# Rank-ordering handshake between TensorE and VectorE (expert ids and slot positions) in the MoE routing prologue

A Trainium2 kernel in raw Bass, reviewed for correctness before it was run.

## The reference

~~~python
import math
import jax, jax.numpy as jnp
from jax import lax
import numpy as np
D_MODEL = 1024
BATCH = 1
SEQ = 256
DEPTH = 1
HEAD_DIM = 64
SB_HEADS = 8
SB_WIDTH = SB_HEADS * HEAD_DIM
RG_BLOCKS = 4
RG_BLOCK_DIM = 64
RG_WIDTH = RG_BLOCKS * RG_BLOCK_DIM
CA_HEADS = 4
CA_WIDTH = CA_HEADS * HEAD_DIM
D_MIX = SB_WIDTH + RG_WIDTH + CA_WIDTH
D_IN = 3 * SB_WIDTH + 2 * RG_WIDTH + CA_WIDTH
IN_SPLITS = (SB_WIDTH, 2 * SB_WIDTH, 3 * SB_WIDTH, 3 * SB_WIDTH + RG_WIDTH, 3 * SB_WIDTH + 2 * RG_WIDTH)
MEM_LEN = 256
CONV_WIDTH = 4
LRU_C = 8.0
SB_BLOCK = 128
N_EXPERTS = 64
TOP_K = 8
N_GROUPS = 8
TOPK_GROUPS = 4
D_EXPERT = 256
D_SHARED = 256
ROUTED_SCALE = 2.5
RMS_EPS = 1e-6
kernel_name = 'hybrid_stickbreak_rglru_memxattn_moe'
def rms_norm(x, g):
    xf = x.astype(jnp.float32)
    y = xf * lax.rsqrt(jnp.mean(xf * xf, axis=-1, keepdims=True) + RMS_EPS)
    return (y * g.astype(jnp.float32)).astype(x.dtype)
def split_heads(t, n_heads):
    b, s, _ = t.shape
    return t.reshape(b, s, n_heads, HEAD_DIM).transpose(0, 2, 1, 3)
def merge_heads(t):
    b, n, s, d = t.shape
    return t.transpose(0, 2, 1, 3).reshape(b, s, n * d)
def stick_breaking_attention(q, k, v):
    b, h, s, d = q.shape
    n_blocks = s // SB_BLOCK
    scale = 1.0 / math.sqrt(d)
    kf = k.astype(jnp.float32)
    vf = v.astype(jnp.float32)
    q_blocks = q.reshape(b, h, n_blocks, SB_BLOCK, d).transpose(2, 0, 1, 3, 4)
    key_pos = jnp.arange(s)
    def one_block(args):
        q_blk, blk = args
        z = jnp.einsum('bhqd,bhkd->bhqk', q_blk.astype(jnp.float32), kf) * scale
        query_pos = blk * SB_BLOCK + jnp.arange(SB_BLOCK)
        strict = key_pos[None, :] < query_pos[:, None]
        log_beta = jax.nn.log_sigmoid(z)
        log_not = jnp.where(strict, jax.nn.log_sigmoid(-z), 0.0)
        between = lax.cumsum(log_not, axis=3, reverse=True) - log_not
        w = jnp.where(strict, jnp.exp(log_beta + between), 0.0)
        return jnp.einsum('bhqk,bhkd->bhqd', w, vf)
    out = lax.map(one_block, (q_blocks, jnp.arange(n_blocks)))
    return out.transpose(1, 2, 0, 3, 4).reshape(b, h, s, d).astype(q.dtype)
def causal_depthwise_conv(x, w, bias):
    s = x.shape[1]
    xp = jnp.pad(x, ((0, 0), (CONV_WIDTH - 1, 0), (0, 0)))
    out = bias
    for tap in range(CONV_WIDTH):
        out = out + w[tap] * xp[:, tap:tap + s]
    return out
def rg_lru(x, w_rgate, b_rgate, w_igate, b_igate, lru_lambda):
    bsz, s, c = x.shape
    xf = x.astype(jnp.float32)
    xb = xf.reshape(bsz, s, RG_BLOCKS, RG_BLOCK_DIM)
    r = jax.nn.sigmoid(jnp.einsum('bsnc,ncd->bsnd', xb, w_rgate.astype(jnp.float32)).reshape(bsz, s, c)
                       + b_rgate.astype(jnp.float32))
    i = jax.nn.sigmoid(jnp.einsum('bsnc,ncd->bsnd', xb, w_igate.astype(jnp.float32)).reshape(bsz, s, c)
                       + b_igate.astype(jnp.float32))
    log_a = -LRU_C * r * jax.nn.softplus(-lru_lambda.astype(jnp.float32))
    a = jnp.exp(log_a)
    u = jnp.sqrt(-jnp.expm1(2.0 * log_a)) * (i * xf)
    def combine(left, right):
        a_l, h_l = left
        a_r, h_r = right
        return a_l * a_r, a_r * h_l + h_r
    _, h = lax.associative_scan(combine, (a, u), axis=1)
    return h
def memory_cross_attention(q, mem, norm_mem_g, w_mem_kv, q_norm_g, k_norm_g):
    mem_n = rms_norm(mem, norm_mem_g)
    k, v = jnp.split(mem_n @ w_mem_kv, 2, axis=-1)
    qh = rms_norm(split_heads(q, CA_HEADS), q_norm_g)
    kh = rms_norm(split_heads(k, CA_HEADS), k_norm_g)
    vh = split_heads(v, CA_HEADS)
    z = jnp.einsum('bhsd,bhmd->bhsm', qh.astype(jnp.float32), kh.astype(jnp.float32)) / math.sqrt(HEAD_DIM)
    p = jax.nn.softmax(z, axis=-1)
    o = jnp.einsum('bhsm,bhmd->bhsd', p, vh.astype(jnp.float32))
    return merge_heads(o).astype(q.dtype)
def hybrid_mixer(x, mem, norm_mix_g, norm_mem_g, w_in, conv_w, conv_b, w_rgate, b_rgate, w_igate,
                 b_igate, lru_lambda, w_mem_kv, q_norm_g, k_norm_g, g_out_sb, g_out_rg, g_out_ca, w_out):
    h = rms_norm(x, norm_mix_g)
    proj = h @ w_in
    q_sb, k_sb, v_sb, x_rg, gate_rg, q_ca = jnp.split(proj, IN_SPLITS, axis=-1)
    o_sb = merge_heads(stick_breaking_attention(split_heads(q_sb, SB_HEADS), split_heads(k_sb, SB_HEADS),
                                                split_heads(v_sb, SB_HEADS)))
    xc = causal_depthwise_conv(x_rg, conv_w, conv_b)
    hr = rg_lru(xc, w_rgate, b_rgate, w_igate, b_igate, lru_lambda)
    o_rg = (jax.nn.gelu(gate_rg.astype(jnp.float32)) * hr).astype(x.dtype)
    o_ca = memory_cross_attention(q_ca, mem, norm_mem_g, w_mem_kv, q_norm_g, k_norm_g)
    y = jnp.concatenate([rms_norm(o_sb, g_out_sb), rms_norm(o_rg, g_out_rg), rms_norm(o_ca, g_out_ca)], axis=-1)
    return y @ w_out
def moe_ffn(xn, w_router, router_bias, w_gate_e, w_up_e, w_down_e, w_gate_sh, w_up_sh, w_down_sh):
    bsz, s, d = xn.shape
    t = xn.reshape(bsz * s, d)
    n_tok = t.shape[0]
    scores = jax.nn.sigmoid(t.astype(jnp.float32) @ w_router.astype(jnp.float32))
    choice = scores + router_bias.astype(jnp.float32)
    grp = choice.reshape(n_tok, N_GROUPS, N_EXPERTS // N_GROUPS)
    grp_score = lax.top_k(grp, 2)[0].sum(axis=-1)
    _, gidx = lax.top_k(grp_score, TOPK_GROUPS)
    gmask = jax.nn.one_hot(gidx, N_GROUPS, dtype=jnp.float32).sum(axis=1) > 0
    emask = jnp.repeat(gmask, N_EXPERTS // N_GROUPS, axis=1)
    _, eidx = lax.top_k(jnp.where(emask, choice, -jnp.inf), TOP_K)
    w = jnp.take_along_axis(scores, eidx, axis=1)
    w = w / (w.sum(axis=-1, keepdims=True) + 1e-20) * ROUTED_SCALE
    rows = jnp.arange(n_tok)[:, None]
    gates = jnp.zeros((n_tok, N_EXPERTS), jnp.float32).at[rows, eidx].set(w)
    def add_expert(acc, params):
        wg, wu, wd, g = params
        hid = jax.nn.silu(t @ wg) * (t @ wu)
        return acc + g[:, None] * (hid @ wd).astype(jnp.float32), None
    routed, _ = lax.scan(add_expert, jnp.zeros((n_tok, d), jnp.float32),
                         (w_gate_e, w_up_e, w_down_e, gates.T))
    shared = (jax.nn.silu(t @ w_gate_sh) * (t @ w_up_sh)) @ w_down_sh
    return (routed + shared.astype(jnp.float32)).reshape(bsz, s, d).astype(xn.dtype)
def setup_inputs(seed: int = 0) -> dict:
    key = jax.random.key(seed)
    ks = jax.random.split(key, 28)
    f = jnp.float32
    L = DEPTH
    def nrm(k, shape, fan_in):
        return jax.random.normal(k, shape, f) * fan_in ** -0.5
    def gain(k, shape):
        return 1.0 + 0.02 * jax.random.normal(k, shape, f)
    def small(k, shape):
        return 0.02 * jax.random.normal(k, shape, f)
    u = jax.random.uniform(ks[11], (L, RG_WIDTH), f, 0.9, 0.999)
    a0 = u ** (1.0 / LRU_C)
    lru_lambda = jnp.log(a0) - jnp.log1p(-a0)
    return {
        'x': jax.random.normal(ks[0], (BATCH, SEQ, D_MODEL), f),
        'mem': jax.random.normal(ks[1], (BATCH, MEM_LEN, D_MODEL), f),
        'norm_mix_g': gain(ks[2], (L, D_MODEL)),
        'norm_mem_g': gain(ks[3], (L, D_MODEL)),
        'w_in': nrm(ks[4], (L, D_MODEL, D_IN), D_MODEL),
        'conv_w': nrm(ks[5], (L, CONV_WIDTH, RG_WIDTH), CONV_WIDTH),
        'conv_b': small(ks[6], (L, RG_WIDTH)),
        'w_rgate': nrm(ks[7], (L, RG_BLOCKS, RG_BLOCK_DIM, RG_BLOCK_DIM), RG_BLOCK_DIM),
        'b_rgate': small(ks[8], (L, RG_WIDTH)),
        'w_igate': nrm(ks[9], (L, RG_BLOCKS, RG_BLOCK_DIM, RG_BLOCK_DIM), RG_BLOCK_DIM),
        'b_igate': small(ks[10], (L, RG_WIDTH)),
        'lru_lambda': lru_lambda,
        'w_mem_kv': nrm(ks[12], (L, D_MODEL, 2 * CA_WIDTH), D_MODEL),
        'q_norm_g': gain(ks[13], (L, HEAD_DIM)),
        'k_norm_g': gain(ks[14], (L, HEAD_DIM)),
        'g_out_sb': gain(ks[15], (L, SB_WIDTH)),
        'g_out_rg': gain(ks[16], (L, RG_WIDTH)),
        'g_out_ca': gain(ks[17], (L, CA_WIDTH)),
        'w_out': nrm(ks[18], (L, D_MIX, D_MODEL), D_MIX),
        'norm_ffn_g': gain(ks[19], (L, D_MODEL)),
        'w_router': nrm(ks[20], (L, D_MODEL, N_EXPERTS), D_MODEL),
        'router_bias': 0.01 * jax.random.normal(ks[21], (L, N_EXPERTS), f),
        'w_gate_e': nrm(ks[22], (L, N_EXPERTS, D_MODEL, D_EXPERT), D_MODEL),
        'w_up_e': nrm(ks[23], (L, N_EXPERTS, D_MODEL, D_EXPERT), D_MODEL),
        'w_down_e': nrm(ks[24], (L, N_EXPERTS, D_EXPERT, D_MODEL), D_EXPERT),
        'w_gate_sh': nrm(ks[25], (L, D_MODEL, D_SHARED), D_MODEL),
        'w_up_sh': nrm(ks[26], (L, D_MODEL, D_SHARED), D_MODEL),
        'w_down_sh': nrm(ks[27], (L, D_SHARED, D_MODEL), D_SHARED),
    }
def reference(x, mem, norm_mix_g, norm_mem_g, w_in, conv_w, conv_b, w_rgate, b_rgate, w_igate, b_igate,
              lru_lambda, w_mem_kv, q_norm_g, k_norm_g, g_out_sb, g_out_rg, g_out_ca, w_out, norm_ffn_g,
              w_router, router_bias, w_gate_e, w_up_e, w_down_e, w_gate_sh, w_up_sh, w_down_sh):
    for layer in range(DEPTH):
        x = x + hybrid_mixer(x, mem, norm_mix_g[layer], norm_mem_g[layer], w_in[layer], conv_w[layer],
                             conv_b[layer], w_rgate[layer], b_rgate[layer], w_igate[layer], b_igate[layer],
                             lru_lambda[layer], w_mem_kv[layer], q_norm_g[layer], k_norm_g[layer],
                             g_out_sb[layer], g_out_rg[layer], g_out_ca[layer], w_out[layer])
        x = x + moe_ffn(rms_norm(x, norm_ffn_g[layer]), w_router[layer], router_bias[layer], w_gate_e[layer],
                        w_up_e[layer], w_down_e[layer], w_gate_sh[layer], w_up_sh[layer], w_down_sh[layer])
    return x
_drawn_inputs = setup_inputs
def setup_inputs(seed=0):
    import zlib
    import numpy as np
    out = dict(_drawn_inputs(seed))
    spreads = {}
    factors = {'b_rgate': 3.591, 'b_igate': 2.779}
    for name, (base, spread) in spreads.items():
        noise = np.random.default_rng([zlib.crc32(name.encode()), seed]).standard_normal(out[name].shape)
        drawn = base * np.exp(spread * noise) if base else spread * noise
        out[name] = __import__('jax').numpy.asarray(drawn.astype(out[name].dtype))
    for name, factor in factors.items():
        out[name] = (out[name] * factor).astype(out[name].dtype)
    return out
~~~

## The kernel before

This version passed the check below.

Parts that the change does not touch are left out, as marked.

~~~python
import concourse.bass as bass
from concourse import mybir
from contextlib import ExitStack
def hybrid_decoder_layer(
    nc: bass.Bass,
    x, x_t, mem, mem_t, vec_t, w_qk, w_v, w_rest, w_mem, wg_t, w_out, w_router, router_bias,
    w_gate_e, w_up_e, w_down_e, w_gate_sh, w_up_sh, w_down_sh, out,
):
    F32, F32R, BF16, I32 = mybir.dt.float32, mybir.dt.float32r, mybir.dt.bfloat16, mybir.dt.int32
    ALU = mybir.AluOpType
    ACT = mybir.ActivationFunctionType
    AX = mybir.AxisListType
    P = 128
    _, SEQ, D = x.shape
    NT = SEQ // P
    KD = D // P
    HD = 64
    SB, RG, CA = 512, 256, 256
    SB_HEADS, CA_HEADS = SB // HD, CA // HD
    NE, GROUPS, DE = w_router.shape[2], 8, w_gate_e.shape[3]
    EG = NE // GROUPS
    KH = DE // P
    SLOTS = 64
    FIXED, HALF, TABLE = 6, 30, 8
    STEPS, SHARED_AT = KD // 2, 18
    EPS = 1e-6
    HUGE = 3.0e38
    SCALE = HD ** -0.5
    CELLS = 18
    WARM_UP = 4
# ... lines 31 to 51 left out
    NG, NV = len(groups), len(rank_of)
# ... lines 53 to 71 left out
    KB = 1024
# ... lines 73 to 128 left out
    NZ = 3 * P
# ... lines 130 to 166 left out
    gate_T = rt("gate_T", [NE, SEQ])
    posv = rt("posv", [P, NT, NV])
    gatesv = rt("gatesv", [P, NT, NV, 2], F32R)
    perm = rt("perm", [NE, NV])
    ids = rt("ids", [1, NV], I32)
    assert rt.offset <= o_O + 12 * KB + 2080 + 6 * KB
    rt = Space(o_O + 12 * KB + 2080 + 8 * KB)
# ... lines 174 to 176 left out
    S = [rt(f"S{b}", [P, SEQ], F32R) for b in range(2)]
# ... lines 178 to 185 left out
    vec = r("vec", [P, 50])
    rank_row = at("rank_row", r.offset, [NE, NV])
    key = at("key", r.offset + 4 * NE, [NE, NE])
    above = at("above", r.offset + 8 * NE, [NE, NE])
# ... lines 190 to 218 left out
    MIX, MEM, GOUT, CW, CB, BR, BI, LAM, QN, KN, GF = 0, 8, 16, 24, 32, 34, 36, 38, 40, 41, 42
    with ExitStack() as ctx:
        ps = ctx.enter_context(nc.psum_tensor("ps", [P, 8, 512], F32))
        U, T, Y, ACC = 0, 1, (2, 3), (4, 5, 6, 7)
        (
# ... lines 224 to 228 left out
            x2T_dve, split_act, rt_ps, score_act, route_dve, count_ps, cnt_dve,
            pick_dve, order_pool, perm_dve, perm_ps, ids_dve, gateT_ps, gateT_act, gatev_ps, split_dve, gather_ps, xg_act, xg_dve, gu_ps,
            sg_act, h_dve, hT_ps, hTs_dve, pt_ps, S_act, gslot_dve, y_ps, yhi_act, ylo_dve,
            ov_pick_dve, ov_gather_ps, ov_xg_act, ov_xg_dve, ov_pt_ps, ov_S_act, ov_gslot_dve, ov_gu_ps,
# ... lines 233 to 235 left out
        ) = [ctx.enter_context(nc.semaphore(name)) for name in """
# ... lines 237 to 240 left out
            score_act route_dve count_ps cnt_dve
            pick_dve order_pool perm_dve perm_ps ids_dve gateT_ps gateT_act gatev_ps split_dve gather_ps xg_act xg_dve gu_ps sg_act h_dve hT_ps hTs_dve pt_ps S_act gslot_dve y_ps             yhi_act ylo_dve ov_pick_dve ov_gather_ps ov_xg_act ov_xg_dve ov_pt_ps ov_S_act
            ov_gslot_dve ov_gu_ps ov_sg_act ov_h_dve ov_hT_ps ov_hTs_dve ov_y_ps ov_yhi_act ov_ylo_dve
            item_dve room_dve caps_dve item_ps extra_dve last_ps out_act out_dve stored tail_loaded residual_ps act_chain dve_chain pool_chain rg_dve ca_ss_dve
            ca_rt_act ca_rs_dve gates_dve ahi_act alo_dve whi_act wlo_dve yg_act ysum_pool g_rt_act
        """.split()]
        wA_loaded = [ctx.enter_context(nc.semaphore(f"wA_loaded{n}")) for n in range(8)]
        wR_loaded = [ctx.enter_context(nc.semaphore(f"wR_loaded{g}")) for g in range(3)]
        cell_loaded = [ctx.enter_context(nc.semaphore(f"cell_loaded{i}")) for i in range(CELLS)]
# ... lines 250 to 265 left out
        SUMS = (26, 33, 34)
        projections = [(g, t, half) for gs, ts in (((0,), (0, 1)), ((1, 2), (0,)), ((1, 2), (1,)))
                       for g in gs for t in ts for half in range(2)]
        ACT_K, DVE_K = [0, 1, 4, 5], [2, 3, 6, 7]
# ... lines 270 to 300 left out
        def _(sp):
# ... lines 302 to 355 left out
            for part, e in loads[CELLS:]:
                if e > FIXED and part == "gate" and e == min(g.experts[0] for g in groups if e in g.experts):
                    sp.wait_ge(ids_dve, 1)
                    n = next(g.n for g in groups if e in g.experts)
                    first, chosen = e, [nc.sync.value_load(ids[0:1, e + i - FIXED - 1:e + i - FIXED], min_val=0, max_val=NE - 1)
# ... lines 361 to 397 left out
        def _(pool):
# ... lines 399 to 447 left out
            at_v = 0
            while at_v < NV:
                n = 1
                while at_v + n < NV and rank_of[at_v + n] == rank_of[at_v] + n:
                    n += 1
                count_up(rank_row[:, at_v:at_v + n], n, rank_of[at_v], 1, 0)
# ... lines 454 to 666 left out
        def _(dve):
# ... lines 668 to 897 left out
                nc.vector.tensor_tensor(xn2T[:, 4 * half:4 * half + 4, t * P:(t + 1) * P],
                                        ps[:, 2 * t + half, :].rearrange("p (k q) -> p k q", k=4),
                                        vec[:, c:c + 4].unsqueeze(2).to_broadcast([P, 4, P]), ALU.mult).then_inc(x2T_dve, 1)
            def low_part(t):
                dve.wait_ge(split_act, t + 1)
                nc.vector.scalar_tensor_tensor(xlo[:, t].rearrange("p k q -> p (k q)"), x1[:, t, :], stat[:, 2 + t:3 + t],
                                               xhi[:, t].rearrange("p k q -> p (k q)").bitcast(F32), ALU.mult,
                                               ALU.subtract).then_inc(split_dve, 1)
            def route():
                def for_both_tiles(op):
                    for t in range(NT):
                        op(t).then_inc(dve_chain, 1)
                    chain[0] += NT
                    dve.wait_ge(dve_chain, chain[0])
                dve.wait_ge(score_act, NT)
                link(nc.vector.tensor_tensor(choice[:], score[:], rbias[:].unsqueeze(1).to_broadcast([P, NT, NE]), ALU.add))
                for g in range(GROUPS):
                    for t in range(NT):
                        nc.vector.max(top8[:, t, g, :], choice[:, t, g * EG:(g + 1) * EG]).then_inc(dve_chain, 1)
                chain[0] += GROUPS * NT
                dve.wait_ge(dve_chain, chain[0])
                link(nc.vector.tensor_tensor(grp[:, :, 0:GROUPS], top8[:, :, :, 0], top8[:, :, :, 1], ALU.add))
                for_both_tiles(lambda t: nc.vector.max(gtop[:, t, :], grp[:, t, :]))
                for_both_tiles(lambda t: nc.vector.match_replace(grep[:, t, :], gtop[:, t, :], grp[:, t, :], -HUGE))
                link(nc.vector.tensor_tensor(grep[:, :, 0:GROUPS], grep[:, :, 0:GROUPS], grp[:, :, 0:GROUPS], ALU.is_equal))
                for_both_tiles(lambda t: nc.vector.scalar_tensor_tensor(
                    cand[:, t, :].rearrange("p (g e) -> p g e", g=GROUPS),
                    grep[:, t, 0:GROUPS].unsqueeze(2).to_broadcast([P, GROUPS, EG]), -HUGE,
                    choice[:, t, :].rearrange("p (g e) -> p g e", g=GROUPS), ALU.mult, ALU.add))
                for_both_tiles(lambda t: nc.vector.max(gtop[:, t, :], cand[:, t, :]))
                for_both_tiles(lambda t: nc.vector.match_replace(repl[:, t, :], gtop[:, t, :], cand[:, t, :], HUGE))
                nc.vector.tensor_scalar(picked[:], repl[:], HUGE, None, ALU.is_equal).then_inc(route_dve, 1)
            x1_mean(0)
            residual(8)
            x1_rstd(0)
            residual(9)
            residual(10)
            residual(11)
            evac_x2T(0, 0)
            evac_x2T(0, 1)
            x1_mean(1)
            evac_x2T(1, 0)
            x1_rstd(1)
            evac_x2T(1, 1)
            low_part(0)
            dve.wait_ge(rb_loaded, 16)
            dve.wait_ge(consts, 3)
            link(nc.vector.memset(grp[:, :, 12:16], -HUGE))
            route()
            dve.wait_ge(route_dve, 1)
            link(nc.vector.tensor_scalar(repl[:], repl[:], HUGE, None, ALU.is_equal))
            low_part(1)
            dve.wait_ge(count_ps, 1)
            link(nc.vector.scalar_tensor_tensor(posm[:], ps[:, T, 0:NT * NE].rearrange("p (t e) -> p t e", t=NT), 1.0,
                                                repl[:], ALU.add, ALU.mult))
            def build_pick(c):
                for column, v, width, n, tile in pick_parts[c]:
                    if tile == 0:
                        link(nc.vector.tensor_copy(one_gate[:, 0:1], ones[:, 0:1]))
                        link(nc.vector.tensor_scalar(one_gate[:, 1:2], ones[:, 0:1], 0.0, None, ALU.mult))
                    for t in range(NT):
                        if tile is not None:
                            nc.vector.tensor_scalar(pick[c % 2][:, t, column:column + P], ident[:], float(t == tile), None,
                                                    ALU.mult).then_inc(pick_dve, 1)
                            continue
                        src = posm[:, t, v:v + n] if v < FIXED else posv[:, t, v - FIXED:v - FIXED + n]
                        nc.vector.tensor_tensor(
                            pick[c % 2][:, t, column:column + n * width].rearrange("p (e s) -> p e s", s=width),
                            iota1[:, 0:width].unsqueeze(1).to_broadcast([P, n, width]),
                            src.unsqueeze(2).to_broadcast([P, n, width]), ALU.is_equal).then_inc(pick_dve, 1)
            build_pick(0)
            dve.wait_ge(order_pool, 1)
            CNT, CNT_COL = NT * NE, 3 * NE + SEQ
            nc.vector.tensor_scalar(pos_T[:], ps[0:NE, T, 3 * NE:3 * NE + SEQ], 513.0, None, ALU.add).then_inc(perm_dve, 1)
            nc.vector.tensor_copy(cnt[:], ps[:, T, CNT:CNT + NE]).then_inc(cnt_dve, 1)
            link(nc.vector.scalar_tensor_tensor(key_col[:], ps[0:NE, T, CNT_COL:CNT_COL + 1], 64.0, bcol[:], ALU.mult, ALU.add))
            dve.wait_ge(cnt_dve, 1)
            link(nc.vector.scalar_tensor_tensor(key[:], cnt[0:NE, :], 64.0, brow[0:NE, :], ALU.mult, ALU.add))
            link(nc.vector.tensor_scalar(above[:], key[:], key_col[:], None, ALU.is_gt))
            link(nc.vector.reduce_sum(rank[:], above[:], AX.X))
            nc.vector.tensor_scalar(perm[:], rank_row[:], rank[:], None, ALU.is_equal).then_inc(perm_dve, 1)
            link(nc.vector.tensor_tensor(gatew[:], repl[:], score[:], ALU.mult))
            link(nc.vector.reduce_sum(stat[:, 4:6], gatew[:], AX.X))
            dve.wait_ge(perm_ps, 1)
            nc.vector.tensor_copy(ids[:], ps[0:1, T, 2 * P:2 * P + NV]).then_inc(ids_dve, 1)
            link(nc.vector.tensor_scalar(stat[:, 4:6], stat[:, 4:6], 1e-20, None, ALU.add))
            link(nc.vector.reciprocal(stat[:, 4:6], stat[:, 4:6]))
            for t in range(NT):
                link(nc.vector.tensor_scalar(gatew[:, t, :], gatew[:, t, :], stat[:, 4 + t:5 + t], 2.5, ALU.mult, ALU.mult))
            def split_gates(dst, src):
                link(nc.vector.tensor_copy(dst[:, :, :, 0:1], src))
                nc.vector.tensor_tensor(dst[:, :, :, 1:2], src, dst[:, :, :, 0:1].bitcast(F32),
                                        ALU.subtract).then_inc(gates_dve, 1)
            split_gates(gates2, gatew[:].unsqueeze(3))
            dve.wait_ge(perm_ps, 2)
            link(nc.vector.tensor_copy(posv[:], ps[:, T, 0:NT * NV].rearrange("p (t v) -> p t v", t=NT)))
            dve.sem_inc(ids_dve, 1)
            build_pick(1)
            def room_left():
                link(nc.vector.tensor_scalar(room[:, 0:1], rank[:], float(HALF), float(SLOTS // 2), ALU.is_lt, ALU.mult))
                for limit, cmp, more in ((2.0, ALU.is_lt, SLOTS), (float(NE - FIXED), ALU.is_ge, SLOTS // 2)):
                    link(nc.vector.tensor_scalar(room[:, 1:2], rank[:], limit, float(more), cmp, ALU.mult))
                    link(nc.vector.tensor_tensor(room[:, 0:1], room[:, 0:1], room[:, 1:2], ALU.add))
                link(nc.vector.tensor_scalar(room[:, 0:1], room[:, 0:1], float(SLOTS // 2), None, ALU.add))
                nc.vector.tensor_scalar(above[:], ident[0:NE, 0:NE], room[:, 0:1], None, ALU.mult).then_inc(room_dve, 1)
            def list_extra():
                link(nc.vector.tensor_tensor(cnt[:], cnt[:], caps[:], ALU.subtract))
                link(nc.vector.tensor_scalar(blk[:], cnt[:], 0.0, None, ALU.is_gt))
                for more in (1, 2, 3):
                    link(nc.vector.scalar_tensor_tensor(blk[:], cnt[:], float(more * SLOTS), blk[:], ALU.is_gt, ALU.add))
                link(nc.vector.tensor_tensor_scan(end[:], blk[:], before[:], 0.0, ALU.add, ALU.add))
                link(nc.vector.tensor_scalar(before[:], end[:], row[:], None, ALU.is_le))
                link(nc.vector.reduce_sum(item[:, 0:1], before[:], AX.X))
                link(nc.vector.tensor_tensor(blk[:], blk[:], before[:], ALU.mult))
                link(nc.vector.reduce_sum(item[:, 1:2], blk[:], AX.X))
                link(nc.vector.tensor_scalar(item[:, 2:3], item[:, 0:1], float(NE), float(SEQ), ALU.is_ge, ALU.mult))
                link(nc.vector.tensor_scalar(item[:, 3:4], item[:, 0:1], 1.0, None, ALU.add))
                link(nc.vector.tensor_scalar(before[:], iota1[:, 0:NE], item[:, 3:4], None, ALU.is_equal))
                link(nc.vector.tensor_tensor(before[:], before[:], caps[:], ALU.mult))
                link(nc.vector.reduce_sum(item[:, 3:4], before[:], AX.X))
                link(nc.vector.tensor_tensor(item[:, 1:2], row[:], item[:, 1:2], ALU.subtract))
                link(nc.vector.tensor_scalar(item[:, 1:2], item[:, 1:2], float(SLOTS), item[:, 3:4], ALU.mult, ALU.add))
                link(nc.vector.tensor_scalar(item[:, 1:2], item[:, 1:2], float(SEQ), item[:, 2:3], ALU.min, ALU.max))
                link(nc.vector.tensor_scalar(item[:, 0:1], item[:, 0:1], float(NE - 1), None, ALU.min))
                nc.vector.tensor_copy(item[:, 3:4], item[:, 1:2]).then_inc(item_dve, 1)
                link(nc.vector.tensor_scalar(end[:, 0:1], end[:, NE - 1:NE], 0.5, 0.25, ALU.mult, ALU.add))
                link(nc.vector.tensor_scalar(end[:, 0:1], end[:, 0:1], 8388608.0, None, ALU.add))
                link(nc.vector.tensor_scalar(end[:, 0:1], end[:, 0:1], -8388608.0, None, ALU.add))
                link(nc.vector.tensor_copy(n_extra[:], end[:, 0:1]))
            def slot_gates(dst, sem, n=2):
                for side in range(n):
                    rws = slice(side * P // n, (side + 1) * P // n)
                    nc.vector.reduce_sum(dst[rws], ps[rws, T, SEQ + 2 * side:SEQ + 2 * side + 2], AX.X).then_inc(sem, 1)
            def hidden(dst, sem):
                nc.vector.tensor_tensor(dst[:].rearrange("q k p -> q (k p)"), e_sg[:], ps[:, U, DE:2 * DE], ALU.mult).then_inc(sem, 1)
            def hidden_T(sem):
                nc.vector.tensor_copy(e_hT[:], ps[:, U, 0:2 * P].rearrange("p (k t) -> p k t", k=KH)).then_inc(sem, 1)
            def extra_pair(i):
                for side in range(2):
                    e = nc.vector.value_load(extra[0:1, bass.ds(2 * i + side, 1)], min_val=0, max_val=NE - 1)
                    first = nc.vector.value_load(extra[0:1, bass.ds(2 * i + (P + side), 1)], min_val=SLOTS // 2, max_val=SEQ)
                    for t in range(NT):
                        nc.vector.tensor_tensor(pick[0][:, t, side * SLOTS:(side + 1) * SLOTS], iota1[:, bass.ds(first, SLOTS)],
                                                posm[:, t, bass.ds(e, 1)].to_broadcast([P, SLOTS]),
                                                ALU.is_equal).then_inc(ov_pick_dve, 1)
                dve.wait_ge(ov_gather_ps, 2 * i + 2)
                nc.vector.tensor_tensor(ov_xg[:, 4:8, :], ps[:, Y[1], :].rearrange("p (a b) -> p a b", a=4),
                                        vec[:, GF + 4:GF + 8].unsqueeze(2).to_broadcast([P, 4, P]), ALU.mult).then_inc(ov_xg_dve, 1)
                dve.wait_ge(ov_S_act, i + 1)
                slot_gates(ov_gslot[:], ov_gslot_dve)
                dve.wait_ge(ov_sg_act, i + 1)
                hidden(e_h, ov_h_dve)
                dve.wait_ge(ov_hT_ps, i + 1)
                hidden_T(ov_hTs_dve)
                dve.wait_ge(ov_gslot_dve, 2 * i + 2)
                for half in range(2):
                    dve.wait_ge(ov_yhi_act, 2 * i + half + 1)
                    c = slice(half * 512, (half + 1) * 512)
                    nc.vector.scalar_tensor_tensor(ylo[:, c], ps[:, Y[half], :], ov_gslot[:], yhi[:, c].bitcast(F32),
                                                   ALU.mult, ALU.subtract).then_inc(ov_ylo_dve, 1)
            def group(g):
                if g is chunks[g.chunk][0] and g.chunk and len(g.steps):
                    dve.wait_ge(pt_ps, g.index)
                    build_pick(g.chunk + 1)
                if g.index == TABLE:
                    dve.wait_ge(item_ps, 1)
                    nc.vector.tensor_copy(extra[:], ps[0:1, T, 0:2 * P]).then_inc(extra_dve, 1)
                dve.wait_ge(sg_act, g.index + 1)
                hidden(e_h, h_dve)
                for step in g.steps[1:]:
                    dve.wait_ge(gather_ps, STEPS * (g.chunk + 1) + step + 1)
                    c = GF + 2 * step
                    nc.vector.tensor_tensor(xg[(g.chunk + 1) % 2][:, 2 * step:2 * step + 2, :],
                                            ps[:, Y[1], :].rearrange("p (k s) -> p k s", k=2),
                                            vec[:, c:c + 2].unsqueeze(2).to_broadcast([P, 2, 2 * P]), ALU.mult).then_inc(xg_dve, 1)
                dve.wait_ge(hT_ps, g.index + 1)
                hidden_T(hTs_dve)
                dve.wait_ge(S_act, g.index + 1)
                slot_gates(gslot[:, g.index % 2:g.index % 2 + 1], gslot_dve, g.n)
                if g.index == 0:
                    room_left()
                if g.index == 1:
                    dve.wait_ge(gatev_ps, 1)
                    split_gates(gatesv, ps[:, U, 0:NT * NV].rearrange("p (t v) -> p t v", t=NT).unsqueeze(3))
                    nc.vector.tensor_copy(caps[:], ps[:, U, 2 * P:2 * P + NE]).then_inc(caps_dve, 1)
                dve.wait_ge(gslot_dve, gates_summed(g))
                for half in range(2):
                    dve.wait_ge(yhi_act, 2 * g.index + half + 1)
                    c = slice(half * 512, (half + 1) * 512)
                    nc.vector.scalar_tensor_tensor(ylo[:, c], ps[:, Y[half], :], gslot[:, g.index % 2:g.index % 2 + 1],
                                                   yhi[:, c].bitcast(F32), ALU.mult, ALU.subtract).then_inc(ylo_dve, 1)
                if g.index == 1:
# ... lines 1090 to 1109 left out
        def _(pe):
# ... lines 1111 to 1228 left out
                    freed(pe, 12)
                    freed(pe, 13)
                freed(pe, 27 + h)
                n = 31 + h // 2
                o = ps[h % 2 * HD:(h % 2 + 1) * HD, n % 4, 0:SEQ]
                for m in range(2):
                    last = mm(o, v_ca[:, m, h * HD:(h + 1) * HD], ca_pT[h % 2][:, m, :], start=m == 0, stop=m == 1)
                last.then_inc(unit_ps if h % 2 else oca_ps, 1)
            def project(u, part=None):
                g, t, half = projections[u]
                if u == 0:
                    pe.wait_ge(wo_loaded, 16)
                if g:
                    pe.wait_ge(x1_dve, projections.index((g - 1, t, half)) + 1)
                chunks = ((0, 1, 2, 3), (4, 5), (6, 7))[g]
                for k in part or chunks:
                    if t == 0 and half == 0:
                        pe.wait_ge(yg_act, k + 1)
                    last = mm(ps[:, ACC[2 * t + half], :], yT[:, k, t * P:(t + 1) * P],
                              wo[:, k, half * 512:(half + 1) * 512], start=k == chunks[0], stop=k == chunks[-1])
                if k == chunks[-1]:
                    last.then_inc(wo_ps, 1)
            project(0, (0, 1, 2))
            for n in range(22, 26):
                unit(n)
            project(0, (3,))
            unit(26)
            project(1)
            unit(27)
            unit(28)
            project(2)
            unit(29)
            unit(30)
            ca_out(0)
            ca_out(1)
            project(3)
            ca_out(2)
            ca_out(3)
            unit(33)
            project(4)
            project(5)
            unit(34)
            for u in range(6, 11):
                project(u)
            pe.wait_ge(rt_loaded, 16)
            def transpose_x1(t):
                pe.wait_ge(x1_dve, 8 + 4 * t)
                for k in range(KD):
                    last = nc.tensor.transpose(ps[:, 2 * t + k // 4, k % 4 * P:(k % 4 + 1) * P], x1[:, t, k * P:(k + 1) * P], ident[:])
                    if k % 4 == 3:
                        last.then_inc(x2T_ps, 1)
            def router(t):
                pe.wait_ge(x2T_dve, 2 * t + 2)
                for k in range(KD):
                    last = mm(ps[:, 2 * t, 0:NE], xn2T[:, k, t * P:(t + 1) * P], w_rt[:, k, :],
                              start=k == 0, stop=k == KD - 1)
                last.then_inc(rt_ps, 1)
            def add_residual():
                for t in range(NT):
                    for half in range(2):
                        last = mm(ps[:, ACC[2 * t + half], :], ident[:], x1[:, t, half * 512:(half + 1) * 512],
                                  start=True, stop=False, skip_group_check=True)
                last.then_inc(residual_ps, 1)
            project(11)
            transpose_x1(0)
            transpose_x1(1)
            router(0)
            router(1)
            add_residual()
            pe.wait_ge(route_dve, 1)
            pe.wait_ge(order_pool, 1)
            pb = ps[:, T, :]
            mm(pb[:, 0:NE], upper[:], picked[:, 0, :], start=True, stop=True)
            mm(pb[:, NE:2 * NE], upper[:], picked[:, 1, :], start=True, stop=False)
            mm(pb[:, NE:2 * NE], ones_b[:], picked[:, 0, :], start=False, stop=True)
            mm(pb[:, 2 * NE:3 * NE], ones_b[:], picked[:, 0, :], start=True, stop=False)
            mm(pb[:, 2 * NE:3 * NE], ones_b[:], picked[:, 1, :], start=False, stop=True)
            pt = ps[0:NE, T, 3 * NE:3 * NE + SEQ + 1]
            mm(pt[:, 0:P], picked[:, 0, :], upper_off[:], start=True, stop=True)
            mm(pt[:, P:SEQ], picked[:, 1, :], upper_off[:], start=True, stop=False)
            mm(pt[:, P:SEQ], picked[:, 0, :], ones_b[:], start=False, stop=True)
            for t in range(NT):
                last = mm(pt[:, SEQ:SEQ + 1], picked[:, t, :], ones_b[:, 0:1], start=t == 0, stop=t == NT - 1)
            last.then_inc(count_ps, 1)
            def gather_step(c, step):
                for k in (2 * step, 2 * step + 1):
                    o = ps[:, Y[step % 2], k % 2 * 2 * P:(k % 2 + 1) * 2 * P]
                    for i, (part, t) in enumerate(((xhi, 0), (xhi, 1), (xlo, 0), (xlo, 1))):
                        last = mm(o, part[:, t, k, :], pick[c % 2][:, t, :], start=i == 0, stop=i == 3)
                last.then_inc(gather_ps, 1)
            def order_ids():
                pe.wait_ge(perm_dve, 2)
                pe.wait_ge(cnt_dve, 1)
                mm(ps[0:1, T, 2 * P:2 * P + NV], row[0:NE, :], perm[:], start=True, stop=True).then_inc(perm_ps, 1)
            def order_slots():
                pe.wait_ge(ids_dve, 1)
                for t in range(NT):
                    last = mm(ps[:, T, t * NV:(t + 1) * NV], pos_T[:, t * P:(t + 1) * P], perm[:], start=True, stop=True)
                last.then_inc(perm_ps, 1)
            pe.wait_ge(split_dve, 2)
            pe.wait_ge(pick_dve, picks_built(0))
            for step in range(STEPS):
                if step >= 2:
                    copied(pe, 0, step - 2)
                gather_step(0, step)
            order_ids()
            def gate_or_up(rows, part, cells, sem, chunk=None):
                w, cols = P // len(cells), slice(0, DE) if part == "gate" else slice(DE, 2 * DE)
                for k in range(KD):
                    if chunk is not None and k % 2 == 0:
                        copied(pe, chunk, k // 2)
                    for side, i in enumerate(cells):
                        last = mm(ps[side * w:(side + 1) * w, U, cols], rows(k, slice(side * w, (side + 1) * w)),
                                  cell_gu[i][:, k, :], start=k == 0, stop=k == KD - 1)
                last.then_inc(sem, 1)
            def hidden_T(h, sem):
                for kk in range(KH):
                    last = nc.tensor.transpose(ps[:, U, kk * P:(kk + 1) * P], h[:, kk, :], ident[:])
                last.then_inc(sem, 1)
            def slots_T(picks, gate_cols, n, sem):
                for t in range(NT):
                    nc.tensor.transpose(ps[:, T, t * P:(t + 1) * P], picks(t).bitcast(F32), ident[:])
                for t in range(NT):
                    last = mm(ps[:, T, SEQ:SEQ + 2 * n], picks(t), gate_cols(t), start=t == 0, stop=t == NT - 1)
                last.then_inc(sem, 1)
            def down(cells, sem, halves=range(2)):
                w = P // len(cells)
                for half in halves:
                    for kk in range(KH):
                        for side, n in enumerate(cells):
                            last = mm(ps[side * w:(side + 1) * w, Y[half], :], e_hT[:, kk, side * w:(side + 1) * w],
                                      cell_d[n][:, kk, half * 512:(half + 1) * 512], start=kk == 0, stop=kk == KH - 1)
                    last.then_inc(sem, 1)
            def scatter(to_token, sem=None, halves=range(2)):
                for half in halves:
                    for t in range(NT):
                        for i, y in enumerate((yhi, ylo)):
                            last = mm(ps[:, ACC[2 * t + half], :], to_token[:, t * P:(t + 1) * P],
                                      y[:, half * 512:(half + 1) * 512], start=False,
                                      stop=sem is not None and i == 1, skip_group_check=True)
                        if sem is not None:
                            last.then_inc(sem, 1)
            def extra_pair(i):
                pe.wait_ge(ov_pick_dve, 4 * i + 4)
                for k in range(KD):
                    for j, (part, t) in enumerate(((xhi, 0), (xhi, 1), (xlo, 0), (xlo, 1))):
                        last = mm(ps[:, Y[k // 4], k % 4 * P:(k % 4 + 1) * P], part[:, t, k, :], pick[0][:, t, 0:P],
                                  start=j == 0, stop=j == 3)
                    if k % 4 == 3:
                        last.then_inc(ov_gather_ps, 1)
                for t in range(NT):
                    nc.tensor.transpose(ps[:, T, t * P:(t + 1) * P], pick[0][:, t, 0:P].bitcast(F32), ident[:])
                for side in range(2):
                    e = nc.tensor.value_load(extra[0:1, bass.ds(2 * i + side, 1)], min_val=0, max_val=NE - 1)
                    for t in range(NT):
                        last = mm(ps[:, T, SEQ + 2 * side:SEQ + 2 * side + 2], pick[0][:, t, 0:P],
                                  gates2[:, t, bass.ds(e, 1), :], start=t == 0, stop=t == NT - 1)
                last.then_inc(ov_pt_ps, 1)
                pe.wait_ge(ov_xg_act, 4 * i + 4)
                pe.wait_ge(ov_xg_dve, i + 1)
                for part, cells in (("gate", (0, 3)), ("up", (1, 4))):
                    for n in cells:
                        pe.wait_ge(cell_loaded[n], 16 * (i + (fills_in_all[n] + 1)))
                    gate_or_up(lambda k, c: ov_xg[:, k, c], part, cells, ov_gu_ps)
                pe.wait_ge(ov_h_dve, i + 1)
                hidden_T(e_h, ov_hT_ps)
                for n in (2, 5):
                    pe.wait_ge(cell_loaded[n], 16 * (i + (fills_in_all[n] + 1)))
                pe.wait_ge(ov_hTs_dve, i + 1)
                down((2, 5), ov_y_ps)
                pe.wait_ge(ov_yhi_act, 2 * i + 2)
                pe.wait_ge(ov_ylo_dve, 2 * i + 2)
                pe.wait_ge(ov_S_act, i + 1)
                scatter(S[0], last_ps)
            def group(g):
                buf, c0 = pick[g.chunk % 2], g.column
                source = xg[g.chunk % 2]
                if g.index == TABLE:
                    pe.wait_ge(item_dve, 1)
                    pe.wait_ge(S_act, g.index)
                    pe.wait_ge(gslot_dve, gates_summed(groups[g.index - 1]))
                    for i in range(2):
                        last = mm(ps[0:1, T, i * P:(i + 1) * P], item[:, i:i + 1], ident[:], start=True, stop=True)
                    last.then_inc(item_ps, 1)
                if g.index:
                    pe.wait_ge(hTs_dve, g.index)
                if g.index == 1:
                    pe.wait_ge(gateT_act, 1)
                if g.index == 2:
                    pe.wait_ge(gates_dve, 2)
                    pe.wait_ge(caps_dve, 1)
                def picked_slots():
                    v = g.v
                    if g.tile is not None:
                        slots_T(lambda t: buf[:, t, c0:c0 + P], lambda t: one_gate[:], g.n, pt_ps)
                        return
                    gate_of = (lambda t: gates2[:, t, v:v + g.n, :]) if v < FIXED else (lambda t: gatesv[:, t, v - FIXED:v - FIXED + g.n, :])
                    slots_T(lambda t: buf[:, t, c0:c0 + P], lambda t: gate_of(t).rearrange("p n two -> p (n two)"), g.n, pt_ps)
                for part in ("gate", "up"):
                    for e in g.experts:
                        wait_loaded(pe, part, e)
# ... lines 1430 to 1452 left out
                if g.index == 0:
                    pe.wait_ge(gates_dve, 1)
                    pe.wait_ge(ids_dve, 2)
                if g.index == TABLE:
                    pe.wait_ge(extra_dve, 1)
# ... lines 1458 to 1467 left out
                if g.index == 1:
                    pe.wait_ge(hTs_dve, 2)
                    pe.wait_ge(room_dve, 1)
                    for t in range(NT):
                        mm(ps[:, U, t * NV:(t + 1) * NV], gate_T[:, t * P:(t + 1) * P], perm[:], start=True, stop=True)
                    mm(ps[:, U, 2 * P:2 * P + NE], ones[0:NE, :], above[:], start=True, stop=True).then_inc(gatev_ps, 1)
                for e in g.experts:
# ... lines 1475 to 1483 left out
                else:
                    down(cells, y_ps)
            pe.sem_inc(ov_gu_ps, 1)
            pe.sem_inc(ov_y_ps, 1)
            for g in groups:
                group(g)
# ... lines 1490 to 1499 left out
def kernel(**inputs):
# ... lines 1501 to 1506 left out
    def add(name, a):
        a = _np.ascontiguousarray(a)
        arrays[f"in_{name}"] = a
        args.append(nc.dram_tensor(f"in_{name}", a.shape, _mybir.dt.from_np(a.dtype), kind="ExternalInput").ap())
# ... lines 1511 to 1514 left out
    rows += [_np.tile(inputs[name][0], 2).reshape(1, 128) for name in ("q_norm_g", "k_norm_g")]
# ... lines 1516 to 1536 left out
    o = nc.dram_tensor("out_0", inputs["x"].shape, _mybir.dt.float32, kind="ExternalOutput").ap()
# ... lines 1538 to 1541 left out
~~~

## The change

The change shortens the path that turns routing ranks into expert ids and permuted slot positions. `order_ids` is issued inside the first gather, after step 2, so the id row reaches VectorE and the weight-load queue sooner. The `posv` copy signals `ids_dve` on its own completion, which replaces a chained wait followed by a separate semaphore increment. `order_slots` no longer stalls TensorE on the id copy and relies on its operands having been awaited by `order_ids`.

~~~diff
--- before.py
+++ after.py
@@ -989,10 +989,10 @@
                 nc.vector.tensor_tensor(dst[:, :, :, 1:2], src, dst[:, :, :, 0:1].bitcast(F32),
                                         ALU.subtract).then_inc(gates_dve, 1)
             split_gates(gates2, gatew[:].unsqueeze(3))
             dve.wait_ge(perm_ps, 2)
-            link(nc.vector.tensor_copy(posv[:], ps[:, T, 0:NT * NV].rearrange("p (t v) -> p t v", t=NT)))
-            dve.sem_inc(ids_dve, 1)
+            nc.vector.tensor_copy(posv[:], ps[:, T, 0:NT * NV].rearrange("p (t v) -> p t v", t=NT)).then_inc(ids_dve, 1)
+            dve.wait_ge(ids_dve, 2)
             build_pick(1)
             def room_left():
                 link(nc.vector.tensor_scalar(room[:, 0:1], rank[:], float(HALF), float(SLOTS // 2), ALU.is_lt, ALU.mult))
                 for limit, cmp, more in ((2.0, ALU.is_lt, SLOTS), (float(NE - FIXED), ALU.is_ge, SLOTS // 2)):
@@ -1320,9 +1320,8 @@
                 pe.wait_ge(perm_dve, 2)
                 pe.wait_ge(cnt_dve, 1)
                 mm(ps[0:1, T, 2 * P:2 * P + NV], row[0:NE, :], perm[:], start=True, stop=True).then_inc(perm_ps, 1)
             def order_slots():
-                pe.wait_ge(ids_dve, 1)
                 for t in range(NT):
                     last = mm(ps[:, T, t * NV:(t + 1) * NV], pos_T[:, t * P:(t + 1) * P], perm[:], start=True, stop=True)
                 last.then_inc(perm_ps, 1)
             pe.wait_ge(split_dve, 2)
@@ -1330,9 +1329,10 @@
             for step in range(STEPS):
                 if step >= 2:
                     copied(pe, 0, step - 2)
                 gather_step(0, step)
-            order_ids()
+                if step == 2:
+                    order_ids()
             def gate_or_up(rows, part, cells, sem, chunk=None):
                 w, cols = P // len(cells), slice(0, DE) if part == "gate" else slice(DE, 2 * DE)
                 for k in range(KD):
                     if chunk is not None and k % 2 == 0:
~~~

## The check

The check is the build for the chip, then a run in the instruction-level simulator with its race detector on. The run must end, and the outputs must be finite and agree with the reference within bounds. The ways it can end:

A. it passes
B. a data race: two accesses to the same memory (SBUF, PSUM or DRAM) that nothing orders, a PSUM bank conflict among them
C. a semaphore race: a wait that different increments can meet, or an increment or clear that is not ordered with a wait and can change what the wait sees
D. deadlock or hang: instructions wait on each other for ever, whether the build finds the cycle, the simulator stops, or the run times out
E. NaN or inf turns up in an output or on the way
F. wrong values: finite, but they differ from the reference by more than the check allows
G. a read of memory that was never written or still holds another tile's data, or an access out of bounds
H. the build refuses the kernel: no space, an operand or instruction that the hardware rules do not allow, or a check of the builder such as low-precision accumulation
I. the chip stops the program with an error

## The review, before the run

**PSUM bank T around `order_slots` (highest risk).** `T` is bank 1.
- `order_ids` writes `ps[0:1, T, 2 * P:2 * P + NV]` and increments `perm_ps` to 1.
- VectorE waits `perm_ps` 1 and reads that row with `nc.vector.tensor_copy(ids[:], ps[0:1, T, 2 * P:2 * P + NV]).then_inc(ids_dve, 1)`.
- `order_slots` then writes `ps[:, T, t * NV:(t + 1) * NV]` on all 128 partitions of the same bank.

The columns appear disjoint. The later use of bank U places `NT * NV` columns below column 256, while the ids start at 256. The bank and quadrant 0 are nevertheless shared. The Trainium skill's PSUM page says a TensorE write and a VectorE read on one bank and quadrant collide even at disjoint columns, and that ordering must be by bank.

The old `pe.wait_ge(ids_dve, 1)` was the edge for exactly this pair. It carried no operand, because `pos_T` and `perm` are covered by `pe.wait_ge(perm_dve, 2)` in `order_ids`.

**Can another wait replace that edge?**
- `order_slots` must run before VectorE passes `dve.wait_ge(perm_ps, 2)`. TensorE therefore cannot have waited on anything VectorE signals after that point, such as `h_dve` of group 0 or `ids_dve` 2.
- Only a VectorE signal between the ids copy and that wait could help. The only cross-engine one there is `gates_dve` 1. Its visible wait, `pe.wait_ge(gates_dve, 1)`, stands beside `pe.wait_ge(ids_dve, 2)`, and that pair must come after `order_slots`.
- `copied(pe, 0, ...)` does not help. VectorE has no chunk-0 `xg` copy between `build_pick(0)` and `build_pick(1)`, so those copies belong to ScalarE.
- The first group's cell loads precede the id-dependent ones, which wait on `ids_dve` in the SP program.
- `perm_dve` 2 precedes the ids copy, so it proves nothing about it.

The call site of `order_slots` is not shown, so a hidden wait is possible but not evident. Issuing `order_ids` earlier makes a real overlap less likely in time, but it adds no happens-before edge. The rest of the kernel respects the bank rule: `slot_gates` waits on `S_act` before reading T, and the TABLE step waits on `S_act` and `gslot_dve` before writing T.

**`order_ids` after step 2.** It waits `perm_dve` 2 and `cnt_dve` 1. VectorE reaches both after `count_ps`, `order_pool` and `build_pick(0)`, none of which needs gather step 3. There is no cycle. Earlier T readers (`posm`, `pos_T`, `cnt`, `key_col`) all finish before the second `perm_dve` increment. Gather accumulation lives in the Y banks and each group is closed, so `start=True` in T clears nothing live.

**`ids_dve` counts.** The ids copy gives 1 and the posv copy gives 2, both on VectorE in order. SP waits for 1. VectorE and TensorE wait for 2. The total is unchanged from the old `sem_inc`. `dve.wait_ge(ids_dve, 2)` precedes `build_pick(1)`, so `posv` is visible to its reader. Dropping one `link` also drops its chain count, so later chain targets stay consistent.

**`perm_ps` counts.** `order_ids` gives 1 and `order_slots` gives 2, in TensorE order. VectorE may now find 2 while waiting for 1, which is harmless to the count. `wait_ge(perm_ps, 2)` still protects the posv read.

**Reuse of T after posv.** TensorE waits `ids_dve` 2, now raised by the copy itself on completion, before `picked_slots`. This is safe.

**Values, shapes, initialisation.** Operands and arithmetic are unchanged. The id row is not overwritten by `order_slots`, so the values should still be right. No new tile, dtype or instruction form appears.

The least trusted place is `order_slots` writing bank T with no wait for the `ids` copy that reads the same bank.

Chances: A 17%, B 74%, C 3%, D 2%, E 0.5%, F 1.5%, G 1%, H 0.5%, I 0.5%.

Forecast: B

## The result

The version failed with a data race.

~~~text
PsumBankConflict: PSUM bank conflict (core 0): PE WRITE(ps) and the earlier DVE READ(ps) both use PSUM bank 1, partitions 0-31, and nothing orders them: the earlier instruction is DVE instruction #228 and engine PE is only synchronized with DVE instructions through #225. Two engines may not access one 2048-byte PSUM bank within the same 32-partition quadrant at the same time, reads included and whether or not their bytes overlap (here partitions 0-0 on DVE and 0-127 on PE): the bank is one single-ported RAM per partition and the hardware does not arbitrate. On trn2 the NEFF runs to completion and NRT reports TRAINIUM_NC_ERROR_TYPE_PSUM_COLLISION (NRT_EXEC_COMPLETED_WITH_ERR, code 1004), a colliding read can return corrupted data and a colliding Activation or DVE write is mostly dropped; measured for every pairing of a PE write, an Activation read or write and a DVE read or write in one block, clean across quadrants and across banks. Order the two with a semaphore wait, or put them on different banks. (neuron-cc's scheduler fences such pairs, in a pass concourse does not run; Tile serializes the accesses to each PSUM bank.)
Prior Instruction I-2697 : DVE TensorCopy wait:S[perm_ps]>=1 out=[dt.int32@ids_170_set:[[58, 1], [1, 58]]] in=[dt.float32@ps_set+768:[[4096, 1], [1, 58]]]  update:S[ids_dve]++1
Current Instruction I-3999 :  PE Matmult out=[dt.float32@ps_set+512:[[4096, 128], [1, 58]]] in=[dt.float32@perm_169_set:[[58, 64], [1, 58]], dt.float32@pos_T_165_set:[[256, 64], [1, 128]]] start_tensor_calc=True stop_tensor_calc=True tile_size=(64, 128) tile_position=(0, 0) 
~~~

## The repair

A later version passed the same check. Against the failing version:

~~~diff
--- before.py
+++ after.py
@@ -1315,18 +1315,19 @@
                     o = ps[:, Y[step % 2], k % 2 * 2 * P:(k % 2 + 1) * 2 * P]
                     for i, (part, t) in enumerate(((xhi, 0), (xhi, 1), (xlo, 0), (xlo, 1))):
                         last = mm(o, part[:, t, k, :], pick[c % 2][:, t, :], start=i == 0, stop=i == 3)
                 last.then_inc(gather_ps, 1)
             def order_ids():
                 pe.wait_ge(perm_dve, 2)
                 pe.wait_ge(cnt_dve, 1)
                 mm(ps[0:1, T, 2 * P:2 * P + NV], row[0:NE, :], perm[:], start=True, stop=True).then_inc(perm_ps, 1)
             def order_slots():
+                pe.wait_ge(ids_dve, 1)
                 for t in range(NT):
                     last = mm(ps[:, T, t * NV:(t + 1) * NV], pos_T[:, t * P:(t + 1) * P], perm[:], start=True, stop=True)
                 last.then_inc(perm_ps, 1)
             pe.wait_ge(split_dve, 2)
             pe.wait_ge(pick_dve, picks_built(0))
             for step in range(STEPS):
                 if step >= 2:
                     copied(pe, 0, step - 2)
                 gather_step(0, step)
~~~

## Why

The fault is the deleted line `pe.wait_ge(ids_dve, 1)` at the head of `order_slots`.

Three accesses to PSUM bank 1 (`T`) follow one another:
1. `order_ids` writes `ps[0:1, T, 2 * P:2 * P + NV]` on TensorE and raises `perm_ps` to 1.
2. VectorE waits for that and reads the row: `nc.vector.tensor_copy(ids[:], ps[0:1, T, 2 * P:2 * P + NV]).then_inc(ids_dve, 1)`.
3. `order_slots` writes `ps[:, T, t * NV:(t + 1) * NV]` on TensorE.

Without the wait, nothing makes step 3 follow step 2.

The message names this pair. The prior instruction is a DVE TensorCopy with `wait:S[perm_ps]>=1`, reading `ps_set+768` and incrementing `ids_dve`. The current one is a PE matmul of `perm` and `pos_T` writing `ps_set+512`.

A bank holds 512 fp32 values. Offset 512 is therefore column 0 of bank 1, the matmul with t = 0, and offset 768 is column 256, which is `2 * P`. With NV = 58 the write covers columns 0 to 57 and the read covers columns 256 to 313. The bytes do not overlap. The conflict comes from sharing the bank on partitions 0-31: the read uses partition 0 and the write uses 0-127.

The message says that PE is synchronized with DVE only through #225, while the read is #228. In code order, the `tensor_scalar` that increments `perm_dve` a second time (writing `perm[:]`) is followed by the `gatew` product, the `reduce_sum` into `stat[:, 4:6]`, and then the `ids` copy. If only these engine instructions are numbered, `perm` is #225 and the `ids` copy is #228. This fits `pe.wait_ge(perm_dve, 2)` in `order_ids` being the last edge from VectorE that TensorE holds. That wait covers the operands `pos_T` and `perm`, but it comes before the `ids` read and proves nothing about it.

The repair is one line: `pe.wait_ge(ids_dve, 1)` returns to `order_slots`. It is a cure and does more than quiet the check. The `ids` copy raises `ids_dve` on its own completion. In the lines printed, the only other increment is on the `posv` copy, which waits for `perm_ps` 2 and so cannot run until `order_slots` has finished. A value of 1 can therefore only mean that the `ids` read is done. The wait adds no cycle: the `ids` copy waits for `perm_ps` 1 from the earlier `order_ids`, the VectorE lines printed before it wait on nothing from `order_slots`, and the repaired version passed.

The rest of the change stays in the passing version, so it does not by itself cause the fault. That covers `order_ids()` issued after `step == 2`, `.then_inc(ids_dve, 1)` on the `posv` copy, and `dve.wait_ge(ids_dve, 2)` before `build_pick(1)`.

Two things are not settled. The call site of `order_slots` is left out, so how close in time the read and the write come is unknown. Whether the values would have been right without the check is not run.

## On a chip

It could do harm on a chip: the Trainium skill's PSUM page reports that a TensorE write and a VectorE read at once on one bank and 32-partition quadrant raise `PSUM_COLLISION` (status 1004), even at disjoint columns, and mostly corrupt the read. Here that read yields the expert ids which the SP queue loads to pick the expert weights, so a bad read could select wrong experts. Whether the two would really overlap in time in this kernel is not run.

## The review in hindsight

The forecast and the cause were both right. The deciding step was to ask what the deleted wait had protected. The review saw that "It carried no operand, because `pos_T` and `perm` are covered by `pe.wait_ge(perm_dve, 2)` in `order_ids`", and so looked for a bank-sharing pair, not a data dependence.

It then closed the escape routes. Any VectorE signal that proves the `ids` read done must come on or after that copy and before `dve.wait_ge(perm_ps, 2)`. Apart from `ids_dve` 1 itself, the only visible cross-engine candidate, `gates_dve` 1, is awaited later on TensorE. The tool's "only synchronized with DVE instructions through #225" agrees.

One sentence was an inference that nothing tested: that issuing `order_ids` earlier makes "a real overlap less likely in time". The call site of `order_slots` is not shown and nothing measured it. The forecast did not depend on it.

## What to carry to other kernels

When a wait is removed because its operands are already awaited elsewhere, list every access to the same PSUM bank and quadrant by any other engine and check that another edge still orders each one. Disjoint columns do not help, because the unit of conflict is the bank within a 32-partition quadrant, reads included. A wait on an earlier signal from the same engine does not cover a read which that engine issues later.
